# Transformer layer with differential attention, a convolution branch and grouped experts

A Trainium2 kernel in raw Bass, and a series of changes to it. Each change is traced through the code, then its result is given.

The kernel runs one layer over five tiles of 128 rows: modulation, projections, rotary embedding, attention, a convolution branch, an output projection, and a router that sends each row to two of sixteen experts. Each engine has its own instruction stream, and named semaphores order the streams; `link` also makes the Scalar and Vector engines wait for their own earlier instructions. In the expert part, Pool scatters rows into `xs_d` by `idx`, and SP loads row tiles into `xtile` and weight panels into the six slots of `ring`. PE multiplies, and the Scalar and Vector engines fill the two halves of `ostage[p]`, which the Scalar queue stores to `os_d` with 16 added to `os_out0` or `os_out1`. After `pairs` trips Pool gathers two rows per token from `os_d` into `ring`, where they are combined and normalized.

## The inputs

The reference program's inputs, by name, type and shape:

~~~text
x_prompt: float32 [1, 128, 1024]
x_sample: float32 [1, 512, 1024]
cache_k: float32 [1, 1, 4, 128, 128]
cache_v: float32 [1, 1, 4, 128, 128]
c: float32 [1, 1024]
c_ctx: float32 [1024]
w_mod: float32 [1, 1024, 6144]
b_mod: float32 [1, 6144]
g_pre1: float32 [1, 1024]
g_post1: float32 [1, 1024]
g_pre2: float32 [1, 1024]
g_post2: float32 [1, 1024]
w_in: float32 [1, 1024, 3072]
conv_w: float32 [1, 3, 512]
lambda_q1: float32 [1, 64]
lambda_k1: float32 [1, 64]
lambda_q2: float32 [1, 64]
lambda_k2: float32 [1, 64]
subln_g: float32 [1, 128]
w_o: float32 [1, 1024, 1024]
w_router_group: float32 [1, 1024, 4]
w_router_expert: float32 [1, 1024, 16]
w_exp_gate: float32 [1, 16, 1024, 512]
w_exp_up: float32 [1, 16, 1024, 512]
w_exp_down: float32 [1, 16, 512, 1024]
~~~

## The kernel

This version passes the check below. Parts that the changes do not touch are left out, as marked.

~~~python
import math
from contextlib import ExitStack
import concourse.bass as bass
from concourse import mybir
F32 = mybir.dt.float32
I32 = mybir.dt.int32
U32 = mybir.dt.uint32
ALU = mybir.AluOpType
ACT = mybir.ActivationFunctionType
AX = mybir.AxisListType.X
P = 128
D = 1024
KC = D // P
L_LAT, L_CTX, L_PAST = 512, 128, 128
TB = (L_LAT + L_CTX) // P
CTX = TB - 1
TOK = TB * P
H, DV, DQ = 4, 128, 64
KEYS = L_PAST + L_LAT
N = 512
NEXP, GROUPS, EPG, FE = 16, 4, 4, 512
EPS = 1e-6
SCALE = 1.0 / math.sqrt(DQ)
LAM_INIT = 0.8 - 0.6 * math.exp(-0.3 * 0)
BIG = 1e30
SLOTS_RING = 6
N_MOD, N_IN, N_O = 6 * D // N, 6, 2
MOD_EARLY = 4
N_PRE = N_MOD + N_IN + N_O
MAX_TILES = NEXP + (2 * TOK - 1) // P
MAX_PAIRS = (MAX_TILES + 1) // 2
XS_TILES = 2 * MAX_PAIRS + 1
def build(nc, a):
    w_mod = a["w_mod"].rearrange("l (k p) n -> p (l k) n", p=P)
    w_in = a["w_in"].rearrange("l (k p) n -> p (l k) n", p=P)
    w_o = a["w_o"].rearrange("l (k p) n -> p (l k) n", p=P)
    w_eg = a["w_exp_gate"].rearrange("l e (k p) n -> (l e) p k n", p=P)
    w_eu = a["w_exp_up"].rearrange("l e (k p) n -> (l e) p k n", p=P)
    w_ed = a["w_exp_down"].rearrange("l e (k p) n -> (l e) p k n", p=P)
    mod_d = nc.dram_tensor("mod_rows", [2, 6 * D], F32).ap()
    xs_d = nc.dram_tensor("expert_rows", [XS_TILES * P, D], F32).ap()
    os_d = xs_d
    ctx = ExitStack()
    with ctx:
        def sb(name, shape, dt=F32):
            return ctx.enter_context(nc.sbuf_tensor(name, shape, dt))
        def sem(name):
            return ctx.enter_context(nc.semaphore(name))
        ring = sb("weight_ring", [P, SLOTS_RING, KC * N])
        x = sb("x_rows", [P, TB, D])
        hT_mem = sb("hT_mem", [P, KC * TOK])
        catT_mem = sb("catT_mem", [P, KC * TOK])
        qkv = sb("qkv_mem", [P, 8 * D + 512])
        work = sb("work", [P, 2048])
        ident = sb("ident", [P, P])
        ones = sb("ones", [P, P])
        tri = sb("tri", [P, P])
        rope = sb("rope_tables", [P, 4, 2, DQ])
        small = sb("small", [P, 256])
        idx = sb("slot_index", [P, 2, TB], U32)
        steer = sb("steer", [1, 32], I32)
        iota = sb("iota_consts", [P, 64])
        wr = sb("router_weights", [P, KC, GROUPS + NEXP])
        ps = ctx.enter_context(nc.psum_tensor("ps", [P, 8, N], F32))
        psf = ps[:, :, :].rearrange("p b n -> p (b n)")
        hT = hT_mem[:, :].rearrange("p (k t) -> p k t", k=KC)
        h2 = hT_mem[:, :].rearrange("p (b d) -> p b d", b=TB)
        catT = catT_mem[:, :].rearrange("p (k t) -> p k t", k=KC)
        xn = qkv[:, 0:TB * D].rearrange("p (b d) -> p b d", b=TB)
        qT = qkv[:, 0:H * TOK].rearrange("p (h t) -> p h t", h=H)
        kT = qkv[:, 2560:2560 + H * 768].rearrange("p (h t) -> p h t", h=H)
        V = qkv[:, 5632:5632 + 6 * N].rearrange("p (b n) -> p b n", b=6)
        bc = qkv[:, 0:8 * D].rearrange("p (v c d) -> p v c d", v=4, c=2)
        def col(i, n=1):
            return small[:, i:i + n]
        condc = col(0, 16).rearrange("p (k c) -> p k c", c=2)
        condr = col(16, 16).rearrange("p (c k) -> p c k", c=2)
        gpre1 = col(32, 8)
        A1 = col(40, 16).rearrange("p (c k) -> p c k", c=2)
        B1 = col(56, 16).rearrange("p (c k) -> p c k", c=2)
        convw = col(72, 12).rearrange("p (t c) -> p t c", t=3)
        ssq, rt, rstd = col(84, 5), col(89, 5), col(94, 5)
        subg = col(99)
        nlam = col(100)
        epsc = col(101)
        lamw = col(102, 4)
        gate = col(106, 10).rearrange("p (j b) -> p j b", j=2)
        mx = col(116, 4).rearrange("p (u c) -> p u c", c=2)
        nm = col(120, 4).rearrange("p (u c) -> p u c", c=2)
        sm = col(124, 4).rearrange("p (u c) -> p u c", c=2)
        rc = col(128, 4).rearrange("p (u c) -> p u c", c=2)
        nr2 = col(132, 2)
        ss2, rt2, rs2 = col(134, 5), col(139, 5), col(144, 5)
        ss3, rt3, rs3 = col(149, 5), col(154, 5), col(159, 5)
        ss4, rt4, rs4 = col(164, 5), col(169, 5), col(174, 5)
        logit = sb("logits", [P, TB, GROUPS + NEXP])
        lamv = hT_mem[:, 0:4 * DQ].rearrange("p (v d) -> p v d", v=4)
        lamp = hT_mem[:, 4 * DQ:6 * DQ].rearrange("p (v d) -> p v d", v=2)
        loaded = [sem(f"panel_loaded{i}") for i in range(SLOTS_RING)]
        S = {n: sem(n) for n in (
            "x_lat_in x_ctx_in cond_in gpre_in convw_in subg_in lam_in rope_in ck_in cv_in wr_in "
            "consts silu_done sq1 rms1 xn_ready lam_prod lam_exp lam_ready "
            "mod_mm mod_row col_mm a1_ready modst0 modst1 modout0 modout1 h_tr hT_lat hT_ctx "
            "z_mm roped v_done qk_tr qkT conv_mm conv_c conv_u conv_y cache_out "
            "s_mm neg_max exp0 exp1 p_ready p_tr pt_act pt_dve pv_mm o_evac "
            "osq osq_mm osr onorm bc0 bc1 bc2 bc3 bc4 bc5 bc6 bc7 "
            "wo_mm sq2 rt2s x2s sq3 rt3s h2s h2_tr h2T_ev lg_mm "
            "oh_ready cum_mm slots steer_ready zero_src zeroed scattered "
            "xs_in0 xs_in1 xs_tr xT_act xT_dve g_mm u_mm sil act_a a_tr aT_ev dn_mm o_act o_dve os_out0 os_out1 "
            "gath0 gath1 ysq yrt yout y_dma dve_chain act_chain pool_chain").split()}
        pre = ([("mod", c) for c in range(MOD_EARLY)] + [("in", c) for c in range(N_IN)]
               + [("mod", c) for c in range(MOD_EARLY, N_MOD)] + [("o", c) for c in range(N_O)])
        place = {item: n for n, item in enumerate(pre)}
        def panel(n):
            return ring[:, n % SLOTS_RING, :].rearrange("p (k n) -> p k n", k=KC)
        def panel_ready(eng, n, i=0):
            eng.wait_ge(loaded[n % SLOTS_RING], 16 * (n // SLOTS_RING + 1) + i)
        def moe_panel(p, j):
            return N_PRE + 3 * p + j
        def mod_mem(c):
            m = catT_mem if c < MOD_EARLY else hT_mem
            b = 1536 * (c % 2) + (0 if c < MOD_EARLY else 1280 * 0)
            return (m[0:2, b:b + 512], m[0:2, b + 512:b + 1024], m[0:2, b + 1024:b + 1536])
        norm_of = {4: "g_post1", 5: "g_post1", 8: "g_pre2", 9: "g_pre2", 10: "g_post2", 11: "g_post2"}
        MODST = {}
        cnt = [0, 0]
        for c in range(N_MOD):
            cnt[c % 2] += 32 if c in norm_of else 16
            MODST[c] = cnt[c % 2]
        ck = catT_mem[:, 3072:3584].rearrange("p (h d) -> p h d", h=H)
        UNITS = [(h, b) for h in range(H) for b in range(TB)]
        def e_buf(u, c):
            return hT_mem[:, 1280 * (u % 2) + 640 * c:1280 * (u % 2) + 640 * c + 640]
        def p_buf(u):
            return hT_mem[:, 2560 + 640 * (u % 2):2560 + 640 * (u % 2) + 640]
        def pt_buf(u):
            return hT_mem[:, 3840 + 640 * (u % 2):3840 + 640 * (u % 2) + 640]
        xtile = [catT_mem[:, 0:1024], catT_mem[:, 1024:2048]]
        ostage = [catT_mem[:, 2048:3072], catT_mem[:, 3072:4096]]
        aT = catT_mem[:, 4096:4608].rearrange("p (k t) -> p k t", k=4)
        act_rows = catT_mem[:, 4608:5120]
        xT = work[:, 0:1024].rearrange("p (k t) -> p k t", k=KC)
        sil = work[:, 1024:1536]
        zero_rows = qkv[:, 8 * D:8 * D + 512]
        gathered = [sem(f"gathered{b}") for b in range(TB)]
        def qr(g):
            return work[:, 1024 + 512 * (g % 2):1536 + 512 * (g % 2)]
        Cst = work[:, 0:TOK]
        CU = work[:, 640:640 + TOK + 4]
        CUl, CUc = CU[:, 0:L_LAT + 2], CU[:, L_LAT + 2:TOK + 4]
        rw = {}
        at = [0]
        def rwork(name, n):
            rw[name] = work[:, 1024 + at[0]:1024 + at[0] + n]
            at[0] += n
        for name, n in (("gm", 5), ("eq", 20), ("oh", 20), ("dg", 20), ("eg", 20), ("sg", 5), ("ps", 5), ("E", 80),
                        ("o1", 80), ("o2", 80), ("m1", 5), ("m2", 5), ("d2", 5), ("e2", 5), ("t80", 80), ("f", 5),
                        ("A", 80), ("R", 80), ("nt", 16), ("st", 16), ("b2", 16), ("r", 5), ("bA", 5), ("bB", 5),
                        ("tt", 16), ("cmp", 160), ("tile", 16), ("np", 1), ("io8", 16), ("e128", 16)):
            rwork(name, n)
        assert at[0] <= 1024
        def yg(b, j):
            return ring[:, b, j * D:(j + 1) * D]
        block = ctx.enter_context(nc.Block())
        @block.sync
        def _(sp):
            def wait_used(n):
                kind, c = pre[n]
                if kind == "mod":
                    sp.wait_ge(S["mod_mm"], c + 1)
                elif kind == "o":
                    sp.wait_ge(S["wo_mm"], TB)
                elif c < 3:
                    sp.wait_ge(S["z_mm"], TB * (c + 1))
                else:
                    sp.wait_ge(S["conv_mm"], 12)
# ... lines 177 to 194 left out
                    else:
                        sp.dma_start(out, src[bass.ds(e, 1), :, :, :].rearrange("a p k n -> p (a k) n")).then_inc(loaded[s], 16)
            expert_panels(0, 0)
            expert_panels(1, 1)
            sp.wait_ge(S["scattered"], 16 * 2 * TB)
            sp.dma_start(xtile[0], xs_d[0:P, :]).then_inc(S["xs_in0"], 16)
            sp.dma_start(xtile[1], xs_d[P:2 * P, :]).then_inc(S["xs_in1"], 16)
            sp.wait_ge(S["steer_ready"], 1)
            later = sp.value_load(steer[0:1, 30:31], min_val=NEXP // 2 - 1, max_val=MAX_PAIRS - 1)
            with sp.Fori(0, later) as i:
                for p in range(2):
                    sp.wait_ge(S["xs_tr"], 2 * i + p + 1)
                    sp.dma_start(xtile[p], xs_d[bass.ds(2 * P * i + (2 + p) * P, P), :]).then_inc(S[f"xs_in{p}"], 16)
                    e = sp.value_load(steer[0:1, bass.ds(2 * i + p + 2, 1)], min_val=0, max_val=NEXP - 1)
                    expert_panels(p, e, i)
            sp.wait_ge(S["xs_tr"], 2 * later + 1)
            sp.dma_start(xtile[0], xs_d[bass.ds(2 * P * later + 2 * P, P), :]).then_inc(S["xs_in0"], 16)
        @block.gpsimd
        def _(pool):
            pool.memset(ident[:, :], 0.0).then_inc(S["pool_chain"], 1)
            pool.memset(tri[:, :], 1.0).then_inc(S["pool_chain"], 1)
            pool.memset(ones[:, :], 1.0).then_inc(S["consts"], 1)
            pool.memset(epsc, EPS).then_inc(S["consts"], 1)
            pool.wait_ge(S["pool_chain"], 2)
            pool.affine_select(out=ident[:, :], in_=ident[:, :], compare_op=ALU.not_equal, fill=1.0, base=0,
                               pattern=[[-1, P]], channel_multiplier=1).then_inc(S["consts"], 1)
            pool.affine_select(out=tri[:, :], in_=tri[:, :], compare_op=ALU.is_gt, fill=0.0, base=0,
                               pattern=[[1, P]], channel_multiplier=-1).then_inc(S["consts"], 1)
            pool.iota(iota[:, 0:16], pattern=[[1, 16]], base=0, channel_multiplier=0,
                      allow_small_or_imprecise_dtypes=True).then_inc(S["consts"], 1)
            pool.wait_ge(S["wo_mm"], 1)
            pool.memset(zero_rows, 0.0).then_inc(S["zero_src"], 1)
            pool.wait_ge(S["zero_src"], 1)
            for t in range(XS_TILES):
                for j in range(2):
                    pool.dma_start(xs_d[t * P:(t + 1) * P, j * 512:(j + 1) * 512], zero_rows).then_inc(S["zeroed"], 16)
            pool.wait_ge(S["zeroed"], 32 * XS_TILES)
            pool.wait_ge(S["slots"], 1)
            for b in range(TB):
                for j in range(2):
                    pool.indirect_dma_start(out=xs_d[:, :], out_offset=bass.IndirectOffsetOnAxis(ap=idx[:, j, b:b + 1], axis=0),
                                            in_=h2[:, b, :], in_offset=None).then_inc(S["scattered"], 16)
            pool.wait_ge(S["steer_ready"], 1)
            pairs = pool.value_load(steer[0:1, 31:32], min_val=NEXP // 2, max_val=MAX_PAIRS)
            pool.wait_ge(S["os_out0"], 16 * pairs)
            pool.wait_ge(S["os_out1"], 16 * pairs)
            pool.tensor_tensor(col(180), epsc, epsc, ALU.add).then_inc(S["pool_chain"], 1)
            pool.wait_ge(S["pool_chain"], 3)
            for b in range(TB):
                for j in range(2):
                    pool.indirect_dma_start(out=yg(b, j), out_offset=None, in_=os_d[:, :],
                                            in_offset=bass.IndirectOffsetOnAxis(ap=idx[:, j, b:b + 1], axis=0)
                                            ).then_inc(gathered[b], 16)
        @block.scalar
        def _(act):
            n_chain = [0]
            def link(ins):
                n_chain[0] += 1
                ins.then_inc(S["act_chain"], 1)
                act.wait_ge(S["act_chain"], n_chain[0])
            with nc.allow_non_contiguous_dma(reason="vectors of the model dimension as columns"):
                act.dma_start(condr[:, 0, :], a["c"].rearrange("b (k p) -> p (b k)", p=P)).then_inc(S["cond_in"], 16)
                act.dma_start(condr[:, 1, :], a["c_ctx"].rearrange("(k p) -> p k", p=P)).then_inc(S["cond_in"], 16)
                def stage_mod(c):
                    brow, grow, _ = mod_mem(c)
                    act.dma_start(brow, a["b_mod"][:, c * N:(c + 1) * N].broadcast_to([2, N])).then_inc(S[f"modst{c % 2}"], 16)
                    if c in norm_of:
                        act.dma_start(grow, a[norm_of[c]][:, (c % 2) * N:(c % 2 + 1) * N].broadcast_to([2, N])).then_inc(S[f"modst{c % 2}"], 16)
                stage_mod(0)
                stage_mod(1)
                act.dma_start(gpre1, a["g_pre1"].rearrange("l (k p) -> p (l k)", p=P)).then_inc(S["gpre_in"], 16)
# ... lines 266 to 282 left out
            link(ins)
            nc.scalar.activation(rt, ssq, ACT.Sqrt, bias=epsc, scale=1.0 / D).then_inc(S["rms1"], 1)
            act.wait_ge(S["lam_prod"], 1)
            nc.scalar.activation(lamw[:, 2:4], lamw[:, 0:2], ACT.Exp).then_inc(S["lam_exp"], 1)
# ... lines 287 to 298 left out
            def qk_out(g):
                part, b = g // TB, g % TB
                act.wait_ge(S["qk_tr"], g + 1)
                dst = qT[:, :, b * P:(b + 1) * P] if part == 0 else kT[:, :, (b + 1) * P:(b + 2) * P]
                nc.scalar.copy(dst, ps[:, 2 + g % 2, :].rearrange("p (h t) -> p h t", h=H)).then_inc(S["qkT"], 1)
# ... lines 304 to 309 left out
            act.dma_start(a["out_v"].rearrange("b l h p d -> p (b l h) d"), V[:, TB, :].rearrange("p (h d) -> p h d", h=H)).then_inc(S["cache_out"], 16)
            act.wait_ge(S["roped"], 2 * TB)
            act.dma_start(a["out_k"].rearrange("b l h p d -> p (b l h) d"), qr(2 * TB - 1).rearrange("p (h d) -> p h d", h=H)).then_inc(S["cache_out"], 16)
            act.wait_ge(S["qk_tr"], 2 * TB + 1)
# ... lines 314 to 323 left out
            def exps(u):
                h, b = UNITS[u]
                nk = KEYS if b < CTX else L_CTX
                for c in range(2):
                    act.wait_ge(S["neg_max"], 2 * u + c + 1)
                    if u >= 2 and c == 0:
                        act.wait_ge(S["p_ready"], u - 1)
                    nc.scalar.activation(e_buf(u, c)[:, 0:nk], psf[:, 1024 * c:1024 * c + nk], ACT.Exp,
                                         bias=nm[:, u % 2, c:c + 1], scale=SCALE,
                                         accum_out=sm[:, u % 2, c:c + 1]).then_inc(S[f"exp{c}"], 1)
            def pt_out(u):
                act.wait_ge(S["p_tr"], u + 1)
                if u >= 2:
                    act.wait_ge(S["pv_mm"], u - 1)
                nk = N if UNITS[u][1] < CTX else L_CTX
                nc.scalar.copy(pt_buf(u)[:, 0:nk], ps[:, 4, 0:nk]).then_inc(S["pt_act"], 1)
            def o_out(u):
                h, b = UNITS[u]
                act.wait_ge(S["pv_mm"], u + 1)
                nc.scalar.copy(catT[:, h, b * P:(b + 1) * P], ps[:, 6 + u % 2, 0:P]).then_inc(S["o_evac"], 1)
# ... lines 344 to 352 left out
            for h in range(H):
                act.wait_ge(S["osq_mm"], h + 1)
                nc.scalar.activation(hT_mem[:, 3840:3840 + TOK], psf[:, 1024 * (h % 2):1024 * (h % 2) + TOK],
                                     ACT.Sqrt, bias=epsc, scale=1.0 / DV).then_inc(S["osr"], 1)
                if h < H - 1:
                    act.wait_ge(S["onorm"], h + 1)
            def send_mod(c):
                act.wait_ge(S["mod_row"], c + 1)
                act.dma_start(mod_d[:, c * N:(c + 1) * N], mod_mem(c)[2]).then_inc(S[f"modout{c % 2}"], 16)
# ... lines 362 to 370 left out
            for b in range(TB):
# ... lines 372 to 374 left out
                link(nc.scalar.activation(h2[:, b, :], psf[:, 1024 * (b % 2):1024 * (b % 2) + D], ACT.Square, accum_out=ss2[:, b:b + 1]))
                nc.scalar.activation(rt2[:, b:b + 1], ss2[:, b:b + 1], ACT.Sqrt, bias=epsc, scale=1.0 / D).then_inc(S["rt2s"], 1)
                act.wait_ge(S["x2s"], b + 1)
                link(nc.scalar.activation(h2[:, b, :], x[:, b, :], ACT.Square, accum_out=ss3[:, b:b + 1]))
                nc.scalar.activation(rt3[:, b:b + 1], ss3[:, b:b + 1], ACT.Sqrt, bias=epsc, scale=1.0 / D).then_inc(S["rt3s"], 1)
                act.wait_ge(S["h2_tr"], b + 1)
                if b >= 1:
                    act.wait_ge(S["lg_mm"], b)
                nc.scalar.copy(work[:, 0:1024], psf[:, 2048:3072]).then_inc(S["h2T_ev"], 1)
            act.wait_ge(S["oh_ready"], 1)
            nc.scalar.activation(rw["eg"], rw["dg"], ACT.Exp).then_inc(S["exp0"], 1)
            nc.scalar.activation(rw["e2"], rw["d2"], ACT.Exp).then_inc(S["exp0"], 1)
            act.wait_ge(S["steer_ready"], 1)
            act.wait_ge(S["scattered"], 16 * 2 * TB)
            act.wait_ge(S["xs_tr"], 1)
            nc.scalar.copy(xT.rearrange("p k t -> p (k t)")[:, 0:512], ps[:, 2, :]).then_inc(S["xT_act"], 1)
            pairs = act.value_load(steer[0:1, 31:32], min_val=NEXP // 2, max_val=MAX_PAIRS)
            with act.Fori(0, pairs) as i:
                for p in range(2):
                    act.wait_ge(S["g_mm"], 2 * i + p + 1)
                    nc.scalar.activation(sil, ps[:, 0, :], ACT.Silu).then_inc(S["sil"], 1)
                    act.wait_ge(S["xs_tr"], 2 * i + p + 2)
                    nc.scalar.copy(xT.rearrange("p k t -> p (k t)")[:, 0:512], ps[:, 2, :]).then_inc(S["xT_act"], 1)
                    act.wait_ge(S["a_tr"], 2 * i + p + 1)
                    nc.scalar.copy(aT.rearrange("p k t -> p (k t)"), ps[:, 4, :]).then_inc(S["aT_ev"], 1)
                    act.wait_ge(S["dn_mm"], 2 * i + p + 1)
                    act.wait_ge(S[f"os_out{p}"], 16 * i)
                    nc.scalar.copy(ostage[p][:, 0:N], ps[:, 5, :]).then_inc(S["o_act"], 1)
                    act.wait_ge(S["o_act"], 2 * i + p + 1)
                    act.wait_ge(S["o_dve"], 2 * i + p + 1)
                    act.dma_start(os_d[bass.ds(2 * P * i + p * P, P), :], ostage[p]).then_inc(S[f"os_out{p}"], 16)
            for b in range(TB):
                act.wait_ge(S["ysq"], b + 1)
                link(nc.scalar.activation(yg(b, 1), yg(b, 0), ACT.Square, accum_out=ss4[:, b:b + 1]))
                nc.scalar.activation(rt4[:, b:b + 1], ss4[:, b:b + 1], ACT.Sqrt, bias=epsc, scale=1.0 / D).then_inc(S["yrt"], 1)
            for b in range(TB):
                act.wait_ge(S["yout"], b + 1)
                dst = a["out_lat"][0, b * P:(b + 1) * P, :] if b < CTX else a["out_ctx"][0, :, :]
                act.dma_start(dst, yg(b, 1)).then_inc(S["y_dma"], 16)
            act.wait_ge(S["y_dma"], 16 * TB)
            act.wait_ge(S["cache_out"], 32)
        @block.vector
        def _(dve):
            n_chain = [0]
            def link(ins):
                n_chain[0] += 1
                ins.then_inc(S["dve_chain"], 1)
                dve.wait_ge(S["dve_chain"], n_chain[0])
            tt, ts, stt = nc.vector.tensor_tensor, nc.vector.tensor_scalar, nc.vector.scalar_tensor_tensor
            dve.wait_ge(S["lam_in"], 64)
# ... lines 425 to 431 left out
            link(tt(nlam, lamw[:, 3:4], lamw[:, 2:3], ALU.subtract))
            link(ts(nlam, nlam, -LAM_INIT, None, ALU.add))
            def mod_row(c):
                brow, grow, row = mod_mem(c)
# ... lines 436 to 442 left out
                if c in norm_of:
                    link(tt(row, src, brow, ALU.add))
                    one = 1.0 if c in (8, 9) else 0.0
                    stt(row, row, one, grow, ALU.add, ALU.mult).then_inc(S["mod_row"], 1)
                else:
                    tt(row, src, brow, ALU.add).then_inc(S["mod_row"], 1)
            for c in range(MOD_EARLY):
                mod_row(c)
            dve.wait_ge(S["gpre_in"], 16)
            dve.wait_ge(S["col_mm"], MOD_EARLY)
            cols = ps[:, 6, 0:32].rearrange("p (s k c) -> p s c k", s=2, c=2)
            link(nc.vector.tensor_copy(B1, cols[:, 0, :, :]))
            link(stt(A1[:, 0, :], cols[:, 1, 0, :], 1.0, gpre1, ALU.add, ALU.mult))
            stt(A1[:, 1, :], cols[:, 1, 1, :], 1.0, gpre1, ALU.add, ALU.mult).then_inc(S["a1_ready"], 1)
            dve.wait_ge(S["a1_ready"], 1)
            for k in range(KC):
                dve.wait_ge(S["h_tr"], k + 1)
                ts(hT[:, k, L_LAT:TOK], ps[:, 2 * (k % 2) + 1, 0:P], A1[:, 1, k:k + 1], B1[:, 1, k:k + 1],
                   ALU.mult, ALU.add).then_inc(S["hT_ctx"], 1)
            dve.wait_ge(S["rope_in"], 32)
            for g in range(2 * TB):
                b = g % TB
                src = ps[:, g % 2, :]
                dve.wait_ge(S["z_mm"], g + 1)
                if g >= 2:
                    dve.wait_ge(S["qk_tr"], g - 1)
                if b == CTX:
                    nc.vector.tensor_copy(qr(g), src).then_inc(S["roped"], 1)
                    continue
                if g >= 1:
                    dve.wait_ge(S["roped"], g)
                t1 = work[:, 0:512]
                t2 = work[:, 512:1024]
                cos = rope[:, b, 0:1, :].broadcast_to([P, 8, DQ])
                sin = rope[:, b, 1, :].rearrange("p (a s d) -> p a s d", a=2, s=2)
                tt(t1.rearrange("p (g d) -> p g d", g=8), src.rearrange("p (g d) -> p g d", g=8), cos, ALU.mult).then_inc(S["dve_chain"], 1)
                n_chain[0] += 1
                sv = src.rearrange("p (g a s d) -> p g a s d", g=8, a=2, s=2)
                tv = t2.rearrange("p (g a s d) -> p g a s d", g=8, a=2, s=2)
                for s in range(2):
                    sn = sin[:, :, s, :].rearrange("p (o a) d -> p o a d", o=1).broadcast_to([P, 8, 2, 16])
                    ins = tt(tv[:, :, :, s, :], sv[:, :, :, 1 - s, :], sn, ALU.mult)
                    if s == 0:
                        ins.then_inc(S["dve_chain"], 1)
                        n_chain[0] += 1
                link(ins)
                tt(qr(g), t1, t2, ALU.add).then_inc(S["roped"], 1)
            dve.wait_ge(S["convw_in"], 48)
            dve.wait_ge(S["qk_tr"], 2 * TB)
            dve.wait_ge(S["cache_out"], 32)
            for edge in (CUl[:, 0:1], CUl[:, L_LAT + 1:L_LAT + 2], CUc[:, 0:1], CUc[:, L_CTX + 1:L_CTX + 2]):
                link(nc.vector.memset(edge, 0.0))
            for cb in range(4):
                dve.wait_ge(S["conv_c"], 2 * cb + 2)
# ... lines 497 to 500 left out
                for n, (buf, lo, ln) in enumerate(((CUl, 0, L_LAT), (CUc, L_LAT, L_CTX))):
                    y = catT[:, 4 + cb, lo:lo + ln]
                    link(ts(y, buf[:, 0:ln], convw[:, 0, cb:cb + 1], None, ALU.mult))
                    link(stt(y, buf[:, 1:ln + 1], convw[:, 1, cb:cb + 1], y, ALU.mult, ALU.add))
                    link(stt(y, buf[:, 2:ln + 2], convw[:, 2, cb:cb + 1], y, ALU.mult, ALU.add))
                    dve.wait_ge(S["conv_mm"], 3 * cb + 3)
                    tt(y, ps[:, 4 + n, 0:ln], y, ALU.mult).then_inc(S["conv_y"], 1)
            def maxes(u):
                nk = KEYS if UNITS[u][1] < CTX else L_CTX
                for c in range(2):
                    dve.wait_ge(S["s_mm"], 2 * u + c + 1)
                    link(nc.vector.reduce_max(mx[:, u % 2, c:c + 1], psf[:, 1024 * c:1024 * c + nk], axis=AX))
                    if u >= 2:
                        dve.wait_ge(S[f"exp{c}"], u - 1)
                    ts(nm[:, u % 2, c:c + 1], mx[:, u % 2, c:c + 1], -SCALE, None, ALU.mult).then_inc(S["neg_max"], 1)
            def combine(u):
                nk = KEYS if UNITS[u][1] < CTX else L_CTX
                dve.wait_ge(S["exp0"], u + 1)
                dve.wait_ge(S["exp1"], u + 1)
                link(nc.vector.reciprocal(rc[:, u % 2, :], sm[:, u % 2, :]))
                link(tt(nr2[:, u % 2:u % 2 + 1], rc[:, u % 2, 1:2], nlam, ALU.mult))
                e2 = e_buf(u, 1)[:, 0:nk]
                link(ts(e2, e2, nr2[:, u % 2:u % 2 + 1], None, ALU.mult))
                if u >= 2:
                    dve.wait_ge(S["p_tr"], u - 1)
                stt(p_buf(u)[:, 0:nk], e_buf(u, 0)[:, 0:nk], rc[:, u % 2, 0:1], e2, ALU.mult, ALU.add).then_inc(S["p_ready"], 1)
            def pt_out(u):
                if UNITS[u][1] == CTX:
                    return
                dve.wait_ge(S["p_tr"], u + 1)
                if u >= 2:
                    dve.wait_ge(S["pv_mm"], u - 1)
                nc.vector.tensor_copy(pt_buf(u)[:, N:KEYS], ps[:, 5, 0:P]).then_inc(S["pt_dve"], 1)
# ... lines 534 to 553 left out
            for b in range(TB):
# ... lines 555 to 561 left out
                link(stt(t, psf[:, 1024 * (b % 2):1024 * (b % 2) + D], rs2[:, b:b + 1], bc[:, 0, c, :], ALU.mult, ALU.mult))
                tt(x[:, b, :], x[:, b, :], t, ALU.add).then_inc(S["x2s"], 1)
                dve.wait_ge(S["rt3s"], b + 1)
                link(nc.vector.reciprocal(rs3[:, b:b + 1], rt3[:, b:b + 1]))
                link(stt(h2[:, b, :], x[:, b, :], rs3[:, b:b + 1], bc[:, 2, c, :], ALU.mult, ALU.mult))
                tt(h2[:, b, :], h2[:, b, :], bc[:, 1, c, :], ALU.add).then_inc(S["h2s"], 1)
            dve.wait_ge(S["lg_mm"], TB)
            dve.wait_ge(S["consts"], 5)
            link(nc.vector.tensor_copy(logit[:, :, :], ps[:, 6, 0:TB * 20].rearrange("p (b n) -> p b n", b=TB)))
            v3 = lambda name, b=TB: rw[name].rearrange("p (b n) -> p b n", b=b)
            bcast = lambda ap, n: ap.rearrange("p (b o) -> p b o", o=1).broadcast_to([P, TB, n])
            G, E16 = logit[:, :, 0:GROUPS], logit[:, :, GROUPS:]
            link(ts(rw["io8"], iota[:, 0:16], -1.0, 16.0, ALU.mult, ALU.add))
            link(ts(rw["e128"], iota[:, 0:16], float(P), None, ALU.mult))
            def first_max(out, vals, m, n):
                io = rw["io8"][:, 0:n].rearrange("p (o n) -> p o n", o=1).broadcast_to([P, TB, n])
                link(nc.vector.reduce_max(m, vals, axis=AX))
                link(tt(out, vals, bcast(m, n), ALU.is_equal))
                link(tt(out, out, io, ALU.mult))
                link(nc.vector.reduce_max(rw["f"], out, axis=AX))
                link(tt(out, out, bcast(rw["f"], n), ALU.is_equal))
            first_max(v3("oh"), G, rw["gm"], GROUPS)
            link(tt(v3("dg"), G, bcast(rw["gm"], GROUPS), ALU.subtract))
            oh4 = rw["oh"].rearrange("p (b g o) -> p b g o", b=TB, o=1).broadcast_to([P, TB, GROUPS, EPG])
            v4 = lambda ap: ap.rearrange("p b (g e) -> p b g e", g=GROUPS)
            link(tt(v4(v3("E")), v4(E16), oh4, ALU.mult))
            link(ts(v4(v3("t80")), oh4, -1.0, BIG, ALU.add, ALU.mult))
            link(tt(v3("E"), v3("E"), v3("t80"), ALU.add))
            first_max(v3("o1"), v3("E"), rw["m1"], NEXP)
            link(stt(v3("E"), v3("o1"), -4 * BIG, v3("E"), ALU.mult, ALU.add))
            first_max(v3("o2"), v3("E"), rw["m2"], NEXP)
            link(tt(v3("A"), v3("o1"), v3("o2"), ALU.add))
            tt(rw["d2"], rw["m2"], rw["m1"], ALU.subtract).then_inc(S["oh_ready"], 1)
            dve.wait_ge(S["exp0"], len(UNITS) + 2)
            link(nc.vector.reduce_sum(rw["sg"], v3("eg"), axis=AX))
            link(nc.vector.reciprocal(rw["ps"], rw["sg"]))
            link(ts(rw["m1"], rw["e2"], 1.0, None, ALU.add))
            link(nc.vector.reciprocal(rw["m2"], rw["m1"]))
            link(tt(gate[:, 0, :], rw["m2"], rw["ps"], ALU.mult))
# ... lines 601 to 605 left out
            for j in range(2, 5):
                link(stt(rw["nt"], cntp, float(P * j), rw["nt"], ALU.is_gt, ALU.add))
            link(nc.vector.tensor_tensor_scan(rw["st"], ones[:, 0:16], rw["nt"], 0.0, ALU.mult, ALU.add))
            link(tt(rw["b2"], rw["st"], rw["nt"], ALU.subtract))
            link(ts(rw["b2"], rw["b2"], float(NEXP - 1), float(P), ALU.add, ALU.mult))
            for j, o in enumerate(("o1", "o2")):
                for out, w in (("r", v3("R")), ("bA", rw["e128"].rearrange("p (o n) -> p o n", o=1).broadcast_to([P, TB, 16])),
# ... lines 613 to 616 left out
                link(stt(rw["bB"], rw["r"], float(P), rw["bB"], ALU.is_ge, ALU.mult))
                link(tt(rw["bA"], rw["bA"], rw["bB"], ALU.add))
                link(tt(rw["r"], rw["r"], rw["bA"], ALU.add))
                link(nc.vector.tensor_copy(idx[:, j, :], rw["r"]))
            dve.wait_ge(S["h2s"], TB)
            nc.vector.tensor_copy(rw["np"], rw["gm"][:, 0:1]).then_inc(S["slots"], 1)
            cmp = rw["cmp"][0:1, :].rearrange("p (t e) -> p t e", t=10)
            link(tt(cmp, rw["st"][0:1, :].rearrange("p (o e) -> p o e", o=1).broadcast_to([1, 10, 16]),
# ... lines 625 to 627 left out
            link(nc.vector.memset(steer[:, :], 0))
            link(nc.vector.tensor_copy(steer[0:1, 16:26], rw["tt"][0:1, 0:10]))
            link(nc.vector.tensor_copy(steer[0:1, 0:16], iota[0:1, 0:16]))
            link(ts(rw["tile"][0:1, 0:5], iota[0:1, 0:5], 2.0, None, ALU.mult))
            link(tt(rw["tile"][0:1, 8:13], rw["st"][0:1, 15:16].broadcast_to([1, 5]), rw["tile"][0:1, 0:5], ALU.is_gt))
            link(nc.vector.reduce_sum(rw["np"][0:1, :], rw["tile"][0:1, 8:13], axis=AX))
            link(ts(rw["np"][0:1, :], rw["np"][0:1, :], float(NEXP // 2), None, ALU.add))
            link(nc.vector.tensor_copy(steer[0:1, 31:32], rw["np"][0:1, :]))
            link(ts(steer[0:1, 30:31], rw["np"][0:1, :], -1.0, None, ALU.add))
            nc.vector.tensor_copy(rw["np"], rw["gm"][:, 0:1]).then_inc(S["steer_ready"], 1)
            dve.wait_ge(S["steer_ready"], 1)
            dve.wait_ge(S["scattered"], 16 * 2 * TB)
            dve.wait_ge(S["xs_tr"], 1)
            nc.vector.tensor_copy(xT.rearrange("p k t -> p (k t)")[:, 512:1024], ps[:, 3, :]).then_inc(S["xT_dve"], 1)
            pairs = dve.value_load(steer[0:1, 31:32], min_val=NEXP // 2, max_val=MAX_PAIRS)
            with dve.Fori(0, pairs) as i:
                for p in range(2):
                    dve.wait_ge(S["sil"], 2 * i + p + 1)
                    dve.wait_ge(S["u_mm"], 2 * i + p + 1)
                    tt(act_rows, ps[:, 1, :], sil, ALU.mult).then_inc(S["act_a"], 1)
                    dve.wait_ge(S["xs_tr"], 2 * i + p + 2)
                    nc.vector.tensor_copy(xT.rearrange("p k t -> p (k t)")[:, 512:1024], ps[:, 3, :]).then_inc(S["xT_dve"], 1)
                    dve.wait_ge(S["dn_mm"], 2 * i + p + 1)
                    dve.wait_ge(S[f"os_out{p}"], 16 * i)
                    nc.vector.tensor_copy(ostage[p][:, N:D], ps[:, 6, :]).then_inc(S["o_dve"], 1)
            for b in range(TB):
                dve.wait_ge(gathered[b], 32)
                link(ts(yg(b, 1), yg(b, 1), gate[:, 1, b:b + 1], None, ALU.mult))
                stt(yg(b, 0), yg(b, 0), gate[:, 0, b:b + 1], yg(b, 1), ALU.mult, ALU.add).then_inc(S["ysq"], 1)
            for b in range(TB):
                c = 1 if b == CTX else 0
                dve.wait_ge(S["yrt"], b + 1)
                link(nc.vector.reciprocal(rs4[:, b:b + 1], rt4[:, b:b + 1]))
                link(stt(yg(b, 0), yg(b, 0), rs4[:, b:b + 1], bc[:, 3, c, :], ALU.mult, ALU.mult))
                tt(yg(b, 1), yg(b, 0), x[:, b, :], ALU.add).then_inc(S["yout"], 1)
        @block.tensor
        def _(pe):
            mm = nc.tensor.matmul
            def mod(c):
                n = place["mod", c]
                panel_ready(pe, n)
                if c >= 2:
                    pe.wait_ge(S["mod_row"], c - 1)
                for k in range(KC):
                    ins = mm(ps[0:2, 4 + c % 2, :], condc[:, k, :], panel(n)[:, k, :], start=(k == 0), stop=(k == KC - 1))
                ins.then_inc(S["mod_mm"], 1)
            def mod_cols(c):
                pe.wait_ge(S["mod_row"], c + 1)
                for j in range(4):
                    o = (4 * c + j) * 2
                    ins = mm(ps[:, 6, o:o + 2], mod_mem(c)[2][:, j * P:(j + 1) * P], ident[0:2, 0:2], start=True, stop=True)
                ins.then_inc(S["col_mm"], 1)
# ... lines 680 to 696 left out
            def transpose_rows(g):
                pe.wait_ge(S["roped"], g + 1)
                if g >= 2:
                    pe.wait_ge(S["qkT"], g - 1)
                for h in range(H):
                    ins = nc.tensor.transpose(ps[:, 2 + g % 2, h * P:(h + 1) * P], qr(g)[:, h * P:(h + 1) * P], ident[:, :])
                ins.then_inc(S["qk_tr"], 1)
            for g in range(3 * TB):
# ... lines 705 to 708 left out
                if 2 <= g < 2 * TB + 2:
                    pe.wait_ge(S["roped"], g - 1)
                elif g >= 2:
                    pe.wait_ge(S["v_done"], g - 2 * TB - 1)
# ... lines 713 to 743 left out
            def scores(u):
                h, b = UNITS[u]
                for c in range(2):
                    if u >= 1:
                        pe.wait_ge(S[f"exp{c}"], u)
                    q = qT[c * DQ:(c + 1) * DQ, h, b * P:(b + 1) * P]
                    if b < CTX:
                        mm(ps[:, 2 * c, :], q, kT[c * DQ:(c + 1) * DQ, h, 0:N], start=True, stop=True)
                        ins = mm(ps[:, 2 * c + 1, 0:P], q, kT[c * DQ:(c + 1) * DQ, h, N:KEYS], start=True, stop=True)
                    else:
                        ins = mm(ps[:, 2 * c, 0:P], q, kT[c * DQ:(c + 1) * DQ, h, KEYS:KEYS + P], start=True, stop=True)
                    ins.then_inc(S["s_mm"], 1)
            def lat_units(u):
                return sum(1 for h, b in UNITS[:u + 1] if b < CTX)
            def p_transposes(u):
                nb = 5 if UNITS[u][1] < CTX else 1
                pe.wait_ge(S["p_ready"], u + 1)
                if u >= 1:
                    pe.wait_ge(S["pt_act"], u)
                    pe.wait_ge(S["pt_dve"], lat_units(u - 1))
                for j in range(nb):
                    ins = nc.tensor.transpose(ps[:, 4 + j // 4, (j % 4) * P:(j % 4 + 1) * P], p_buf(u)[:, j * P:(j + 1) * P], ident[:, :])
                ins.then_inc(S["p_tr"], 1)
# ... lines 767 to 800 left out
            def router(b):
                pe.wait_ge(S["h2s"], b + 1)
                if b >= 1:
                    pe.wait_ge(S["h2T_ev"], b)
                for k in range(KC):
                    ins = nc.tensor.transpose(ps[:, 4 + k // 4, (k % 4) * P:(k % 4 + 1) * P], h2[:, b, k * P:(k + 1) * P], ident[:, :])
                ins.then_inc(S["h2_tr"], 1)
                pe.wait_ge(S["h2T_ev"], b + 1)
                for k in range(KC):
                    ins = mm(ps[:, 6, b * 20:(b + 1) * 20], work[:, k * P:(k + 1) * P], wr[:, k, :], start=(k == 0), stop=(k == KC - 1))
                ins.then_inc(S["lg_mm"], 1)
# ... lines 812 to 825 left out
            A = rw["A"].rearrange("p (b n) -> p b n", b=TB)
# ... lines 827 to 833 left out
            def x_transposes(p):
                for k in range(KC):
                    ins = nc.tensor.transpose(ps[:, 2 + k // 4, (k % 4) * P:(k % 4 + 1) * P], xtile[p][:, k * P:(k + 1) * P], ident[:, :])
                ins.then_inc(S["xs_tr"], 1)
            pe.wait_ge(S["xs_in0"], 16)
            pe.wait_ge(S["steer_ready"], 1)
            x_transposes(0)
            pairs = pe.value_load(steer[0:1, 31:32], min_val=NEXP // 2, max_val=MAX_PAIRS)
            with pe.Fori(0, pairs) as i:
                for p in range(2):
                    t = 2 * i + p
                    slots = [moe_panel(p, j) for j in range(3)]
                    ready = lambda n: pe.wait_ge(loaded[n % SLOTS_RING], 16 * i + 16 * (n // SLOTS_RING + 1))
                    pe.wait_ge(S["xT_act"], t + 1)
                    pe.wait_ge(S["xT_dve"], t + 1)
                    for j in range(2):
                        ready(slots[j])
                        w = ring[:, slots[j] % SLOTS_RING, :].rearrange("p (k n) -> p k n", k=KC)
                        for k in range(KC):
                            ins = mm(ps[:, j, :], xT[:, k, :], w[:, k, :], start=(k == 0), stop=(k == KC - 1))
# ... lines 854 to 863 left out
                    pe.wait_ge(S["aT_ev"], t + 1)
                    ready(slots[2])
                    w = ring[:, slots[2] % SLOTS_RING, :].rearrange("p (k n) -> p k n", k=4)
                    for k in range(4):
                        for j in range(2):
                            ins = mm(ps[:, 5 + j, :], aT[:, k, :], w[:, k, j * N:(j + 1) * N], start=(k == 0), stop=(k == 3))
                    ins.then_inc(S["dn_mm"], 1)
_INS = ["x_prompt", "x_sample", "cache_k", "cache_v", "c", "c_ctx", "w_mod", "b_mod", "g_pre1", "g_post1", "g_pre2",
        "g_post2", "w_in", "conv_w", "lambda_q1", "lambda_k1", "lambda_q2", "lambda_k2", "subln_g", "w_o",
        "w_router_group", "w_router_expert", "w_exp_gate", "w_exp_up", "w_exp_down"]
_OUTS = [("out_ctx", (1, 128, 1024)), ("out_lat", (1, 512, 1024)),
         ("out_k", (1, 1, 4, 128, 128)), ("out_v", (1, 1, 4, 128, 128))]
def rope_tables():
    import numpy as np
    t = np.arange(L_LAT)
    inv = (np.float32(10000.0) ** (-np.arange(16, dtype=np.float32) / np.float32(16))).astype(np.float32)
    ar = (t // 64).astype(np.float32)[:, None] * inv
    ac = (t % 64).astype(np.float32)[:, None] * inv
    ang = np.concatenate([ar, ar, ac, ac], -1)
    sign = np.concatenate([-np.ones(16), np.ones(16)] * 2).astype(np.float32)
    return np.stack([np.cos(ang), np.sin(ang) * sign]).astype(np.float32)
def kernel(**inputs):
# ... lines 886 to 890 left out
    for name in _INS:
        v = np.ascontiguousarray(inputs[name])
        arrays[f"in_{name}"] = v
        aps[name] = nc.dram_tensor(f"in_{name}", v.shape, mybir.dt.from_np(v.dtype), kind="ExternalInput").ap()
    arrays["rope"] = rope_tables()
    aps["rope"] = nc.dram_tensor("rope", arrays["rope"].shape, F32, kind="ExternalInput").ap()
    for name, shape in _OUTS:
        aps[name] = nc.dram_tensor(name, shape, F32, kind="ExternalOutput").ap()
# ... lines 899 to 902 left out
~~~

## The check

Each version is built for the chip and then run in the instruction-level simulator with its race detector on. The run must end, and the outputs must be finite and agree with the reference within bounds. A version can fail by a data race (a PSUM bank conflict among them), a semaphore race, a deadlock, NaN or inf, wrong values, a read of memory that it has not written, or a refusal by the build. The simulator fills memory that was never written with NaN and refuses most reads of bytes that still belong to an earlier tile.

## Change 1, to the kernel above

~~~diff
--- before.py
+++ after.py
@@ -38,8 +38,8 @@
     w_eu = a["w_exp_up"].rearrange("l e (k p) n -> (l e) p k n", p=P)
     w_ed = a["w_exp_down"].rearrange("l e (k p) n -> (l e) p k n", p=P)
     mod_d = nc.dram_tensor("mod_rows", [2, 6 * D], F32).ap()
-    xs_d = nc.dram_tensor("expert_rows", [XS_TILES * P, D], F32).ap()
-    os_d = xs_d
+    xs_d = nc.dram_tensor("expert_in_rows", [XS_TILES * P, D], F32).ap()
+    os_d = nc.dram_tensor("expert_out_rows", [2 * MAX_PAIRS * P, D], F32).ap()
     ctx = ExitStack()
     with ctx:
         def sb(name, shape, dt=F32):
@@ -469,8 +469,6 @@
                 if b == CTX:
                     nc.vector.tensor_copy(qr(g), src).then_inc(S["roped"], 1)
                     continue
-                if g >= 1:
-                    dve.wait_ge(S["roped"], g)
                 t1 = work[:, 0:512]
                 t2 = work[:, 512:1024]
                 cos = rope[:, b, 0:1, :].broadcast_to([P, 8, DQ])
~~~

The change gives os_d a DRAM tensor of its own, apart from xs_d, and removes the Vector engine's wait on roped before it writes t1 and t2. Two things are to be checked: whether every os_d row that idx names is stored before it is gathered, and whether the add into qr(g) has finished reading t1 and t2 before the next group's multiplies overwrite them.

`os_d` has 2 * 13 * 128 = 3328 rows, and the Scalar queue stores tile 2 * i + p on every trip. `rw["np"]` is 8 plus one for each of 0, 2, 4, 6, 8 below the last entry of `st`, so 2 * pairs tiles cover the 16 first tiles and every overflow tile. Pool waits for `16 * pairs` on both store semaphores, the full count, so this place holds.

In group 0 the three multiplies into `t1` and `t2` raise `dve_chain`, `link(ins)` waits for them, and `tt(qr(g), t1, t2, ALU.add)` raises only `roped`. Group 1 then waits for `z_mm` at 2, and its `qk_tr` wait applies only from g = 2. PE's wait on `roped` in the projection loop also begins at g = 2 and covers groups up to g - 2.

The Trainium skill's VectorE page says that the flush between Vector instructions is no data fence and that an instruction not held starts earlier. No semaphore therefore stands between group 0's add reading `t1` and group 1's first multiply writing the same 512 columns of `work`.

Verdict: it fails with a data race.

Result: the version failed with a data race.

~~~text
RaceCondition: Single-core race (core 0)
WRITE(work) without proper synchronization with prior op READ(work) which is DVE instruction #29, but this WRITE is only synchronized with DVE instructions through #28.
Prior Instruction I-931 : DVE TensorTensor wait:S[dve_chain]>=9 out=[dt.float32@work_set+1024:[[2048, 128], [1, 512]]] in=[dt.float32@work_set:[[2048, 128], [1, 512]], dt.float32@work_set+512:[[2048, 128], [1, 512]]] op=AluOpType.add  update:S[roped]++1
Current Instruction I-933 : DVE TensorTensor wait:S[z_mm]>=2 out=[dt.float32@work_set:[[2048, 128], [1, 512]]] in=[dt.float32@ps_set+512:[[4096, 128], [1, 512]], dt.float32@rope_tables_set+128:[[512, 128], [0, 8], [1, 64]]] op=AluOpType.mult  update:S[dve_chain]++1
~~~

## Change 2, to the kernel above

~~~diff
--- before.py
+++ after.py
@@ -215,6 +215,8 @@
             pool.memset(tri[:, :], 1.0).then_inc(S["pool_chain"], 1)
             pool.memset(ones[:, :], 1.0).then_inc(S["consts"], 1)
             pool.memset(epsc, EPS).then_inc(S["consts"], 1)
+            pool.memset(col(181), 0.0).then_inc(S["os_out0"], 16)
+            pool.memset(col(182), 0.0).then_inc(S["os_out1"], 16)
             pool.wait_ge(S["pool_chain"], 2)
             pool.affine_select(out=ident[:, :], in_=ident[:, :], compare_op=ALU.not_equal, fill=1.0, base=0,
                                pattern=[[-1, P]], channel_multiplier=1).then_inc(S["consts"], 1)
@@ -236,8 +238,8 @@
                                             in_=h2[:, b, :], in_offset=None).then_inc(S["scattered"], 16)
             pool.wait_ge(S["steer_ready"], 1)
             pairs = pool.value_load(steer[0:1, 31:32], min_val=NEXP // 2, max_val=MAX_PAIRS)
-            pool.wait_ge(S["os_out0"], 16 * pairs)
-            pool.wait_ge(S["os_out1"], 16 * pairs)
+            pool.wait_ge(S["os_out0"], 16 * pairs + 16)
+            pool.wait_ge(S["os_out1"], 16 * pairs + 16)
             pool.tensor_tensor(col(180), epsc, epsc, ALU.add).then_inc(S["pool_chain"], 1)
             pool.wait_ge(S["pool_chain"], 3)
             for b in range(TB):
@@ -398,7 +400,7 @@
                     act.wait_ge(S["a_tr"], 2 * i + p + 1)
                     nc.scalar.copy(aT.rearrange("p k t -> p (k t)"), ps[:, 4, :]).then_inc(S["aT_ev"], 1)
                     act.wait_ge(S["dn_mm"], 2 * i + p + 1)
-                    act.wait_ge(S[f"os_out{p}"], 16 * i)
+                    act.wait_ge(S[f"os_out{p}"], 16 * i + 16)
                     nc.scalar.copy(ostage[p][:, 0:N], ps[:, 5, :]).then_inc(S["o_act"], 1)
                     act.wait_ge(S["o_act"], 2 * i + p + 1)
                     act.wait_ge(S["o_dve"], 2 * i + p + 1)
@@ -648,7 +650,7 @@
                     dve.wait_ge(S["xs_tr"], 2 * i + p + 2)
                     nc.vector.tensor_copy(xT.rearrange("p k t -> p (k t)")[:, 512:1024], ps[:, 3, :]).then_inc(S["xT_dve"], 1)
                     dve.wait_ge(S["dn_mm"], 2 * i + p + 1)
-                    dve.wait_ge(S[f"os_out{p}"], 16 * i)
+                    dve.wait_ge(S[f"os_out{p}"], 16 * i + 16)
                     nc.vector.tensor_copy(ostage[p][:, N:D], ps[:, 6, :]).then_inc(S["o_dve"], 1)
             for b in range(TB):
                 dve.wait_ge(gathered[b], 32)
~~~

The change adds two Pool memsets that raise os_out0 and os_out1 by 16, and raises by 16 the waits on them in the Pool, Scalar and Vector streams. Two things are to be checked: whether every wait on os_out0 and os_out1 still stands for the same number of landed stores, and whether col(181) and col(182) are columns of small that nothing else uses.

Each store semaphore receives 16 from its memset and 16 from each store. Before trip i's own store the largest value is 16 + 16 * i, because that store is issued only after the Scalar copy and the wait on `o_dve`. The Scalar and Vector waits ask for `16 * i + 16`, so the memset and all i earlier stores must have finished, the same i stores as the old `16 * i`.

Pool asks for `16 * pairs + 16`, the total of one memset and `pairs` stores, before the gathers read `os_d` and write `ring`. Trip 0 asks for 16 with no store behind it; the memsets supply it, since they stand before Pool's first wait, `pool.wait_ge(S["pool_chain"], 2)`. No circle forms.

`small` has 256 columns, and its highest named view, `rs4`, is `col(174, 5)`, which ends at column 178. Pool's add writes `col(180)`. Columns 181 and 182 fall outside every one of these, so the memsets touch no live value, and the counts of `consts` and `pool_chain` do not change.

Verdict: it passes the check.

Result: the version passed the check.

## Change 3, to the kernel above

~~~diff
--- before.py
+++ after.py
@@ -38,8 +38,8 @@
     w_eu = a["w_exp_up"].rearrange("l e (k p) n -> (l e) p k n", p=P)
     w_ed = a["w_exp_down"].rearrange("l e (k p) n -> (l e) p k n", p=P)
     mod_d = nc.dram_tensor("mod_rows", [2, 6 * D], F32).ap()
-    xs_d = nc.dram_tensor("expert_rows", [XS_TILES * P, D], F32).ap()
-    os_d = xs_d
+    xs_d = nc.dram_tensor("expert_in_rows", [XS_TILES * P, D], F32).ap()
+    os_d = nc.dram_tensor("expert_out_rows", [2 * MAX_PAIRS * P, D], F32).ap()
     ctx = ExitStack()
     with ctx:
         def sb(name, shape, dt=F32):
@@ -238,8 +238,7 @@
             pairs = pool.value_load(steer[0:1, 31:32], min_val=NEXP // 2, max_val=MAX_PAIRS)
             pool.wait_ge(S["os_out0"], 16 * pairs)
             pool.wait_ge(S["os_out1"], 16 * pairs)
-            pool.tensor_tensor(col(180), epsc, epsc, ALU.add).then_inc(S["pool_chain"], 1)
-            pool.wait_ge(S["pool_chain"], 3)
+            pool.wait_ge(S["slots"], 1)
             for b in range(TB):
                 for j in range(2):
                     pool.indirect_dma_start(out=yg(b, j), out_offset=None, in_=os_d[:, :],
~~~

The change gives os_d its own DRAM tensor and replaces Pool's add into col(180), with its pool_chain wait, by a wait on slots before the gathers. Two things are to be checked: whether the waits on os_out0 and os_out1 alone order the gathers behind the last os_d stores and the last reads of ring, and whether every os_d row that idx names has been stored.

Pool took `pool.wait_ge(S["slots"], 1)` once before the scatter, so the second one is met at once and the `os_out` waits carry the order. Each asks for `16 * pairs`, and `pairs` stores at 16 each give exactly that, so every store into `os_d` has landed. The last store for p = 1 follows the Scalar engine's wait for `dn_mm` at 2 * pairs, which the final down matmul raises. The Trainium skill's TensorE page says that matmuls complete in program order, so every read of `ring` is over. SP's calls load 2 + 2 * (pairs - 1) panel sets, all consumed by those tiles, so no load into `ring` is outstanding.

First tiles start at `e128`, tiles 0 to 15, and overflow tiles are based on `st` - `nt`, ending at tile 15 plus the last entry of `st`. `rw["np"]` is 8 plus half that entry, rounded up, so tiles 0 to 2 * pairs - 1 include them all. The loop stores all 128 rows of each, and at most 26 tiles fit the new tensor's 3328 rows.

Verdict: it passes the check.

Result: the version passed the check.
